# A change to a kernel

A Trainium2 kernel in Tile. Each change is traced through the code before it is run; then its result is given, and at the end why.

## The inputs

From the reference program:

~~~python
D_MODEL = 1024
BATCH = 1
SEQ = 256
DEPTH = 2
GRID_W = 64
CTX_LEN = 256
EPS = 1e-6
ROPE_BASE = 10000.0
Q_BLOCK = 128
F32 = jnp.float32
ML_HEADS = 4
ML_DH = 64
ML_W = ML_HEADS * ML_DH
ML_CHUNK = 128
ML_COLS = 4 * ML_W + 4 * ML_HEADS
MLA_HEADS = 4
MLA_Q_RANK = 192
MLA_KV_RANK = 128
MLA_NOPE = 64
MLA_ROPE = 32
MLA_V = 64
MLA_W = MLA_HEADS * MLA_V
MLA_COLS = MLA_Q_RANK + MLA_KV_RANK + MLA_ROPE
SW_HEADS = 4
SW_KV_HEADS = 2
SW_DH = 64
SW_WINDOW = 128
SW_BLOCK = 128
SW_W = SW_HEADS * SW_DH
SW_COLS = (SW_HEADS + 2 * SW_KV_HEADS) * SW_DH
LRU_W = 256
LRU_BLOCKS = 4
LRU_BW = LRU_W // LRU_BLOCKS
LRU_CONV = 4
LRU_C = 8.0
LRU_COLS = 2 * LRU_W
D_IN = ML_COLS + MLA_COLS + SW_COLS + LRU_COLS
D_MIX = ML_W + MLA_W + SW_W + LRU_W
COL_SPLITS = (ML_COLS, ML_COLS + MLA_COLS, ML_COLS + MLA_COLS + SW_COLS)
D_FF = 2816
N_EXPERTS = 8
TOP_K = 2
D_FF_EXPERT = 3584
kernel_name = 'hybrid_mlstm_mla_swa_rglru_moe_dit'
~~~

The reference program's inputs, by name, type and shape:

~~~text
x: float32 [1, 256, 1024]
c: float32 [1, 1024]
ctx: float32 [1, 256, 1024]
c_ctx: float32 [1024]
ada_w: float32 [2, 1024, 6144]
ada_b: float32 [2, 6144]
norm_mix: float32 [2, 1024]
norm_ffn: float32 [2, 1024]
w_in: float32 [2, 1024, 2416]
w_out: float32 [2, 1024, 1024]
ml_gate_b: float32 [2, 16]
ml_out_norm: float32 [2, 256]
mla_q_norm: float32 [2, 192]
mla_w_uq: float32 [2, 192, 384]
mla_kv_norm: float32 [2, 128]
mla_w_ukv: float32 [2, 128, 512]
mla_q_gain: float32 [2, 96]
mla_k_gain: float32 [2, 96]
sw_q_gain: float32 [2, 64]
sw_k_gain: float32 [2, 64]
sw_sink: float32 [2, 4]
lru_conv_w: float32 [2, 4, 256]
lru_conv_b: float32 [2, 256]
lru_wa: float32 [2, 2, 4, 64, 64]
lru_ba: float32 [2, 2, 256]
lru_wx: float32 [2, 2, 4, 64, 64]
lru_bx: float32 [2, 2, 256]
lru_lam: float32 [2, 2, 256]
ffn_w13: float32 [1, 1024, 5632]
ffn_w2: float32 [1, 2816, 1024]
moe_router: float32 [1, 1024, 8]
moe_router_b: float32 [1, 8]
moe_w13: float32 [1, 8, 1024, 7168]
moe_w2: float32 [1, 8, 3584, 1024]
~~~

## The kernel

This version passes the check below. Parts that the changes do not touch are left out, as marked.

~~~python
from contextlib import ExitStack, contextmanager
from itertools import chain
import numpy as np
import concourse.bass as bass
import concourse.tile as tile
from concourse import mybir
F32 = mybir.dt.float32
F32R = mybir.dt.float32r
I32 = mybir.dt.int32
AF = mybir.ActivationFunctionType
OP = mybir.AluOpType
AX = mybir.AxisListType
PSUM = bass.MemoryType.PSUM
D = 1024
KD = 8
NT = 512
CT, LT = slice(0, 256), slice(256, 512)
SEGS = (CT, LT)
EPS = 1e-6
D_FF = 2816
FE = 3584
NE = 8
FIRST = 0
SLOTS = {7: (128,), 0: (128, 32), 1: (128,), 2: (64,), 3: (64,), 4: (64,), 5: (64,), 6: (32,)}
BEYOND = ((0, 160, 128), (1, 128, 128), (2, 64, 128), (3, 64, 64), (4, 64, 64), (5, 64, 64), (6, 32, 64), (7, 128, 128))
CONST_COLS = {
# ... lines 27 to 31 left out
OFF, SPAN = {}, {}
# ... lines 33 to 39 left out
NCONST = _o
def shape_constants():
    c = np.zeros((128, NCONST), np.float32)
    def put(name, a):
        _, _, o, w = OFF[name]
        c[:a.shape[0], o:o + w] = a
# ... lines 46 to 55 left out
    def rope(dim):
        nf = dim // 4
        fr = (np.float32(10000.0) ** (-np.arange(nf, dtype=np.float32) / np.float32(nf))).astype(np.float32)
        cs = np.ones((4, 128, dim), np.float32)
        sn = np.zeros((4, 128, dim), np.float32)
        for h, q in enumerate((rows, cols)):
            a = q.astype(np.float32)[:, None] * fr[None, :]
            co, si = np.cos(a), np.sin(a)
            o = h * dim // 2
            cs[2:, :, o:o + dim // 2] = np.concatenate([co, co], 1).reshape(2, 128, -1)
            sn[2:, :, o:o + dim // 2] = np.concatenate([-si, si], 1).reshape(2, 128, -1)
        return [x.transpose(1, 0, 2).reshape(128, -1) for x in (cs, sn)]
# ... lines 68 to 71 left out
    put("fold", np.tile(np.eye(32), (4, 1)))
# ... lines 73 to 79 left out
    put("iota", np.tile(np.arange(320), (128, 1)))
    put("idx8", np.tile(np.arange(8), (128, 1)))
    put("rev8", np.tile(8 - np.arange(8), (128, 1)))
    put("tri8", np.tile((np.arange(8)[None, :] < np.arange(8)[:, None]).reshape(1, 64), (128, 1)))
    return c
def overlap(gens, n):
    live = []
    gens = list(gens)
    i = 0
    while gens or live:
        if gens and i % n == 0:
            live.append(gens.pop(0))
        i += 1
        for g in list(live):
            if next(g, live) is live:
                live.remove(g)
        yield
class Parts:
    def __init__(self, tiles, n):
        self.tiles, self.n = tiles, n
    def run(self, k, n):
        return self.tiles[k // self.n][:, k % self.n:k % self.n + n]
    def __getitem__(self, ix):
        _, k, *rest = ix
        return self.tiles[k // self.n][(slice(None), k % self.n, *rest)]
class Net:
    def __init__(self, tc, I, out, dbg=None, stage=99):
        self.tc, self.nc, self.I, self.out, self.dbg, self.stage = tc, tc.nc, I, out, dbg or {}, stage
        self.es = ExitStack()
        self.cp = self.es.enter_context(tc.tile_pool(name="const", bufs=1))
        self.cst = {}
        self.bg, self.aside = [], set()
        self.n = self.nload = self.phase = 0
        self.spare = None
    @contextmanager
    def psum(self, name, **tags):
        with self.tc.tile_pool(name=name, bufs=1, space=PSUM) as self.ps:
            self.banks = tags
            yield
    def dump(self, name, ap, rows=None):
        if name in self.dbg:
            dst = self.dbg[name]
            self.nc.sync.dma_start(dst, ap)
    def C(self, name):
        g, o, _, w = OFF[name]
        return self.cst[g][:, o:o + w]
    def load_consts(self, group, mk):
        a, b = SPAN[group]
        self.cst[group] = mk("c_" + group, (128, b - a))
        (self.nc.scalar if group == "base" else self.nc.sync).dma_start(self.cst[group], self.I["consts"][:, a:b])
    def bank(self, tag="A"):
        self.n += 1
        if tag not in self.banks:
            tag = next(iter(self.banks))
        return self.ps.tile([128, 512], F32, name=f"bank{tag}{self.n}", tag=tag, bufs=self.banks[tag])
    def load_w(self, shape, name, *parts):
        _, K, W = shape
        n = min(K, self.load // W)
        rs = []
        for k in range(0, K, n):
# ... lines 140 to 143 left out
            else:
                r = self.wp.tile([128, m, W], F32, name=name, tag="raw", bufs=self.nraw)
# ... lines 146 to 149 left out
    def split_w(self, raw, shape, name):
        _, K, W = shape
        n = min(K, self.piece // W)
        his, los = [], []
        with self.tc.high_priority(offset=self.ahead):
            for k in range(0, K, n):
                hi = self.wp.tile([128, n, W], F32R, name=name + "h", tag="whi", bufs=self.nhl)
                lo = self.wp.tile([128, n, W], F32R, name=name + "l", tag="wlo", bufs=self.nhl)
# ... lines 158 to 176 left out
    def weights(self, shape, name, src):
        with self.tc.high_priority(offset=self.ahead):
            r = self.load_w(shape, name, (slice(None), src))
        return self.split_w(r, shape, name)
    def setup(self):
        nc, cp, I = self.nc, self.cp, self.I
# ... lines 183 to 188 left out
        self.load_consts("base", lambda n, s: cp.tile(list(s), F32, name=n))
# ... lines 190 to 194 left out
        self.ident = self.C("ident")
        b = self.bank()
        nc.tensor.transpose(b[:, 0:16], p0, self.ident[0:16, 0:16])
        sl = self.sl = self.cp.tile([128, 16], F32, name="sl")
        self.stat = self.mp.tile([128, 8, 32], F32, name="stat")
# ... lines 200 to 208 left out
        self.pc1 = cp.tile([128, 128], F32, name="pc1")
# ... lines 210 to 212 left out
        self.mod = [cp.tile([128, 48, 2], F32, name=f"mod{l}") for l in range(2)]
        self.amod = {}
    def params(self):
        nc, cp, I = self.nc, self.cp, self.I
# ... lines 217 to 230 left out
        self.pc2 = cp.tile([128, 128], F32, name="pc2")
        self.rowp = cp.tile([128, 2, 196], F32, name="rowp")
# ... lines 233 to 244 left out
    def load_x(self):
        nc, cp = self.nc, self.cp
        xs = [cp.tile([128, 4, NT], F32, name=f"xT{k}") for k in range(2)]
        self.xT, self.dead = [xs[k // 4][:, k % 4] for k in range(KD)], xs[1]
        self.ssq = cp.tile([128, NT], F32, name="ssq")
# ... lines 250 to 255 left out
        self.tsq = cp.tile([128, 4], F32, name="tsq")
        part = cp.tile([128, 4, 2], F32, name="tsqp")
# ... lines 258 to 271 left out
        src = self.I["ada_w"][l, :, g * 1024:(g + 1) * 1024].rearrange("(k p) c -> p k c", p=128)
        rs, b = {}, None
        def own(eng):
            return self.tc.issue_after(self.anchor(eng)) if aside else ExitStack()
        def mark(ins):
            if aside:
                self.aside.add(ins.ins.name)
        def load(k):
            r = rs[k] = mk("adaw", (128, 1024))
            with own(nc.sync) if aside else self.tc.high_priority(offset=2000):
                mark(nc.sync.dma_start(r, src[:, k]))
# ... lines 283 to 317 left out
        src = self.I["ada_w"][l, :, n * 512:(n + 1) * 512].rearrange("(k p) c -> p k c", p=128)
# ... lines 319 to 333 left out
        for _ in range(lag):
# ... lines 335 to 343 left out
        for _ in range(lag):
# ... lines 345 to 360 left out
    def beside(self, gen, rate):
        self.bg.append([gen, rate if isinstance(rate, tuple) else (rate, rate), 0.0])
    def anchor(self, eng):
        for i in reversed(self.nc.cur_bb.bb.instructions):
            if i.engine == eng.engine and i.name not in self.aside:
                return i
    def tick(self, n=1.0):
        self.made = self.anchor(self.nc.vector)
        for q in list(self.bg):
            q[2] += q[1][self.phase] * n
            while q[2] >= 1:
                q[2] -= 1
                if next(q[0], self) is self:
                    self.bg.remove(q)
                    break
    def finish(self):
        for q in self.bg:
            for _ in q[0]:
                pass
        self.bg = []
    def scale_mod(self, l, which, ns=2, ks=slice(0, 8)):
        if (l, which) not in self.amod:
            self.amod[l, which] = self.cp.tile([128, 8, 2], F32, name=f"am{l}{which}")
        a = self.amod[l, which][:, ks, 0:ns]
        o, g = 8 + 24 * which, l * 64 + 8 * which
        g = self.pc1[:, g:g + 8][:, ks].unsqueeze(2).to_broadcast([128, ks.stop - ks.start, ns])
        self.nc.vector.scalar_tensor_tensor(a, self.mod[l][:, o:o + 8, 0:ns][:, ks], 1.0, g, op0=OP.add, op1=OP.mult)
# ... lines 388 to 403 left out
    def split_h(self, k, h, mk):
        nc = self.nc
        hi, lo = mk(f"hh{k}", F32R), mk(f"hl{k}", F32R)
        nc.scalar.activation(hi, h, AF.Copy)
        nc.vector.tensor_tensor(lo, h, hi.bitcast(F32), op=OP.subtract)
        self.hh.append(hi)
        self.hl.append(lo)
# ... lines 411 to 446 left out
        def modulated(u):
            self.scale_mod(0, 0, ks=slice(4 * u, 4 * u + 4))
            for k in range(4 * u, 4 * u + 4):
                for s in range(2):
                    v, a, b = xn[k][:, SEGS[s]], self.amod[0, 0][:, k, 1 - s:2 - s], self.mod[0][:, k, 1 - s:2 - s]
                    if s:
                        nc.scalar.activation(v, v, AF.Identity, scale=a, bias=b)
                    else:
                        nc.vector.tensor_scalar(v, v, a, b, op0=OP.mult, op1=OP.add)
                self.split_h(k, xn[k], mk)
        raw = lambda n, sh: self.T4(n, sh) if n == "adaw" else self.T2(n, shape=sh)
        scale, shift = (self.ada(0, g, raw, tag, 0, False) for g, tag in ((1, "C"), (0, "A")))
        for _ in range(8):
# ... lines 460 to 464 left out
        for _ in range(8):
            next(shift)
        for _ in chain(scale, shift):
# ... lines 468 to 471 left out
    def square_x(self, k, c0=0):
        nc = self.nc
        if k == 0:
            nc.scalar.activation(self.ssq[:, c0:], self.xT[k][:, c0:], AF.Square)
            return
        sq = self.wp.tile([128, NT], F32, name="sqx", tag="sqx", bufs=1)
        if k == 7:
            self.sq7 = sq
        for c in SEGS:
            if c.start >= c0:
                nc.scalar.activation(sq[:, c], self.xT[k][:, c], AF.Square)
        if k < 7:
            nc.vector.tensor_tensor(self.ssq[:, c0:], self.ssq[:, c0:], sq[:, c0:], op=OP.add)
    def mm3(self, out, whi, wlo, hhi, hlo, start, stop):
        t = self.nc.tensor
        t.matmul(out, lhsT=whi, rhs=hhi, start=start, stop=False)
        t.matmul(out, lhsT=whi, rhs=hlo, start=False, stop=False)
        t.matmul(out, lhsT=wlo, rhs=hhi, start=False, stop=stop)
    N4, N6 = 5, 4
    def T2(self, name, dt=F32, shape=(128, NT)):
        return self.mp.tile(list(shape), dt, name=name, tag="t2", bufs=self.N2)
    def T4(self, name, shape):
        return self.mp.tile(list(shape), F32, name=name, tag="t4", bufs=self.N4)
    def T6(self, name, shape):
        return self.mp.tile(list(shape), F32, name=name, tag="t6", bufs=self.N6)
    def win_unit(self, l, segs, name):
        W = sum(w for _, _, w in segs)
        with self.tc.high_priority(offset=self.ahead):
            r = self.load_w([128, 8, W], name,
                            *[(slice(o, o + w),
                               self.I["w_in"][l, :, c:c + w].rearrange("(k p) c -> p k c", p=128)) for o, c, w in segs])
        return self.split_w(r, [128, 8, W], name)
    def proj_T(self, w, a, b, c0=0):
        hi, lo = w
        bk = self.bank()
        for k in range(KD):
            self.mm3(bk[0:b - a, c0:], hi[:, k, a:b], lo[:, k, a:b], self.hh[k][:, c0:], self.hl[k][:, c0:],
                     k == 0, k == KD - 1)
        self.tick()
        return bk
    def proj_T2(self, w):
        hi, lo = w
        bs = [self.bank() for _ in range(2)]
        for k in range(KD):
            for c, b in enumerate(bs):
                s = slice(c * 128, c * 128 + 128)
                t, x, y = self.nc.tensor, self.hh[k], self.hl[k]
                t.matmul(b, lhsT=hi[:, k, s], rhs=x, start=(k == 0), stop=False)
                t.matmul(b, lhsT=lo[:, k, s], rhs=x, start=False, stop=False)
                t.matmul(b, lhsT=hi[:, k, s], rhs=y, start=False, stop=(k == KD - 1))
        self.tick(2)
        return bs
    def proj_N(self, w, t, W):
        hi, lo = w
        bk = self.bank()
        T = self.nc.tensor
        s = slice(t * 128, (t + 1) * 128)
        for k in range(KD):
            T.matmul(bk[:, :W], lhsT=self.hh[k][:, s], rhs=hi[:, k, :], start=(k == 0), stop=False)
            T.matmul(bk[:, :W], lhsT=self.hh[k][:, s], rhs=lo[:, k, :], start=False, stop=False)
            T.matmul(bk[:, :W], lhsT=self.hl[k][:, s], rhs=hi[:, k, :], start=False, stop=(k == KD - 1))
        self.tick(0.5)
        return bk
    def emit_y(self, i, y, c0):
        nc = self.nc
        hi, lo = (self.yp(f"y{p}{i}", F32R, (128, NT - c0)) for p in "hl")
        nc.scalar.activation(hi, y[:, c0:], AF.Copy)
        nc.vector.tensor_tensor(lo, y[:, c0:], hi.bitcast(F32), op=OP.subtract)
        self.yh[i], self.yl[i] = hi, lo
    def rstd(self, out, ss, dim):
        V = self.nc.vector
        n = ss.shape[-1]
        x, u = (self.mp.tile([128, n], F32, name=f"nw{i}", tag=f"nw{i}", bufs=2) for i in range(2))
        yi = self.mp.tile([128, n], I32, name="nwi", tag="nwi", bufs=2)
# ... lines 546 to 553 left out
    def tables(self, l):
        nc, mp = self.nc, self.mp
# ... lines 556 to 559 left out
        sw = mp.tile([128, 192], F32, name="gsw")
# ... lines 561 to 565 left out
        self.tab = mp.tile([128, 2, 4, 192], F32, name="tab")
# ... lines 567 to 570 left out
    def mlstm_gates(self, l, gs):
        nc, mp = self.nc, self.mp
# ... lines 573 to 579 left out
        V = nc.vector
# ... lines 581 to 584 left out
        one = self.C("ones")[0:32, 0:1]
        def scan(dst, d0, d1, init, op0, op1):
            V.tensor_tensor_scan(dst[0:32], d0(0, None), d1(0, None), init, op0=op0, op1=op1)
            r = dst[32:64]
            V.tensor_tensor_scan(r[:, CT][:, ::-1], d0(1, CT), d1(1, CT), init, op0=op0, op1=op1)
            V.tensor_tensor_scan(r[:, LT][:, ::-1], d0(1, LT), d1(1, LT), r[:, 0:1], op0=op0, op1=op1)
        def view(t):
            return lambda d, s: t[0:32] if d == 0 else t[32:64, s][:, ::-1]
# ... lines 593 to 602 left out
        self.acol = mp.tile([128, 4, 64], F32, name="acol")
        self.emcol = mp.tile([128, 4, 64], F32, name="emcol")
# ... lines 605 to 609 left out
    def mlstm_consts(self):
        nc, mp = self.nc, self.mp
        self.selr = mp.tile([64, 64], F32R, name="selr")
        self.identr = mp.tile([128, 128], F32R, name="identr")
        self.maskr = mp.tile([128, 2, 2, 128], F32R, name="maskr")
        with self.tc.issue_after(self.made):
            nc.vector.tensor_copy(self.selr, self.ident[0:64, 0:64])
            nc.vector.tensor_copy(self.identr, self.ident)
            for d in range(2):
                for i in range(2):
                    nc.vector.tensor_copy(self.maskr[:, d, i], self.C("mask_b" if d else "mask_f"))
    def mlstm(self, l, full):
        nc, mp = self.nc, self.mp
        V = nc.vector
# ... lines 624 to 639 left out
        def runs(d, s, ts):
            ts = list(ts)
            out = []
            for t in ts:
                if out and out[-1][1] == t:
                    out[-1][1] = t + 1
                else:
                    out.append([t, t + 1])
            return [(a, z, *place[d, s, a]) for a, z in out]
        def decays(h):
            E = Es[h] = [self.T2(f"E{i}") for i in range(len(rows))]
# ... lines 651 to 666 left out
        def products(h):
            E = Es[h]
            hp = slice(64 * (h % 2), 64 * (h % 2) + 64)
            for s in range(4):
                yield
                lo = max(t0, 2 * (s // 2)) * 128
                st = self.bank("B")
                nc.tensor.matmul(st[:, lo:], lhsT=self.kT[h // 2][hp, s * 128:(s + 1) * 128], rhs=self.qT[h // 2][hp, lo:],
                                 start=True, stop=True)
                for d in range(2):
                    for a, z, i, o in runs(d, s, see[d][s]):
                        e = E[i][:, o * 128:(o + z - a) * 128]
                        V.tensor_tensor(e, st[:, a * 128:z * 128], e, op=OP.mult)
        def values(h):
            E = Es[h]
            for d in range(2):
# ... lines 683 to 692 left out
                den = mp.tile([128, nt], F32, name="den", tag="den", bufs=4)
# ... lines 694 to 699 left out
                else:
                    tmp = mp.tile([128, nt, 64], F32, name="htmp", tag="htmp", bufs=2)
# ... lines 702 to 721 left out
        ss = mp.tile([128, nt * 4], F32, name="hss")
# ... lines 723 to 735 left out
    def items(self, i0, full, heads, sink=None):
        return [dict(i0=i0, h=h, head=hd, t=t, w=256 if t < 2 else 512, sink=sink, last=t == 3)
                for h, hd in enumerate(heads) for t in ((0, 1, 2, 3) if full else (2, 3))]
    def attend(self, items, full):
        nc, mp = self.nc, self.mp
        V = nc.vector
        c0 = 0 if full else 256
        obs = {}
        def scores(q):
# ... lines 745 to 753 left out
            nm = mp.tile([128, 4], F32, name="nm", tag="nm", bufs=8)
# ... lines 755 to 761 left out
            P = q["P"] = self.T2("P")
# ... lines 763 to 768 left out
        def turn(q, i):
            w = q["w"]
            b = self.bank("A")
            for s in range(0, w, 128):
                nc.tensor.transpose(b[:, s:s + 128], q["P"][:, s:s + 128], self.ident)
            pt = q["PT"] = self.T2("PT")
            if i % 2:
                nc.scalar.activation(pt[:, :w], b[:, :w], AF.Copy)
            else:
                V.tensor_copy(pt[:, :w], b[:, :w])
        def value(q):
            i0, h, t, w = q["i0"], q["h"], q["t"], q["w"]
            c, p = h // 2, 64 * (h % 2)
            if (i0, c) not in obs:
                obs[i0, c] = self.bank("B")
            ob = obs[i0, c]
            for s in range(w // 128):
                nc.tensor.matmul(ob[p:p + 64, t * 128:(t + 1) * 128], lhsT=q["head"][2](s), rhs=q["PT"][:, s * 128:(s + 1) * 128],
                                 start=(s == 0), stop=(s == w // 128 - 1))
            if q["last"] and p:
                self.emit_y(i0 + c, ob, c0)
        n = len(items)
        for i in range(n + 4):
# ... lines 792 to 797 left out
            yield
    def rope(self, dst, x, parts, t0, nf, tmp):
        nc = self.nc
        nt, nh, w = x.shape[1:]
        pr = lambda a: a.rearrange("p t h (a s f) -> p (t h a) s f", s=2, f=nf)
        nc.scalar.activation(pr(tmp), pr(x)[:, :, ::-1, :], AF.Copy)
        for a, z, o in parts:
            tb = lambda i: self.tab[:, i, t0:t0 + nt, o:o + w].unsqueeze(2).to_broadcast([128, nt, z - a, w])
            nc.gpsimd.tensor_tensor(tmp[:, :, a:z], tmp[:, :, a:z], tb(1), op=OP.mult)
            nc.vector.tensor_tensor(x[:, :, a:z], x[:, :, a:z], tb(0), op=OP.mult)
        nc.vector.tensor_tensor(dst, x, tmp, op=OP.add)
    def mla(self, l, full):
        nc, mp = self.nc, self.mp
        V = nc.vector
# ... lines 812 to 817 left out
        Q = self.T6("Q", (128, nq, 4, 96))
        K = self.T6("K", (128, 4, 4, 96))
# ... lines 820 to 835 left out
        kr = mp.tile([128, 4, 1, 32], F32, name="kr")
        V.tensor_copy(kr.rearrange("p t h c -> p (t h c)"), bk[:, 0:128])
        n1, n2 = 16, nq * 4
        ss = mp.tile([128, n1 + 2 * n2 + 4], F32, name="mss")
# ... lines 840 to 851 left out
        sq = mp.tile([128, 4, 32], F32, name="krsq")
# ... lines 853 to 857 left out
        def bc(a, z, w):
            return ss[:, a:z].unsqueeze(2).to_broadcast([128, z - a, w])
# ... lines 860 to 866 left out
        self.rope(kr, kr, ((0, 1, 160),), 0, 8, mp.tile([128, 4, 1, 32], F32, name="krt"))
        nc.gpsimd.tensor_copy(K[:, :, :, 64:96], kr.to_broadcast([128, 4, 4, 32]))
        yield
        gq = mp.tile([96, 1], F32, name="gq")
# ... lines 871 to 886 left out
    def swa(self, l, full):
        nc, mp = self.nc, self.mp
        V = nc.vector
        t0 = 0 if full else 2
        X = self.swx
        Xv = X.rearrange("p t h c -> p (t h) c")
        ss = mp.tile([128, 24], F32, name="xss")
# ... lines 894 to 898 left out
        V.tensor_tensor(Xv, Xv, ss.unsqueeze(2).to_broadcast([128, 24, 64]), op=OP.mult)
# ... lines 900 to 928 left out
    def lru_params(self, l):
        nc, mp = self.nc, self.mp
# ... lines 931 to 938 left out
        if l == 0:
            lam = self.pc2[:, 52:60]
            t = mp.tile([128, 8], F32, name="lamt")
            self.nsp = self.cp.tile([128, 2, 8], F32, name="nsp")
# ... lines 943 to 950 left out
    def lru_gates(self, l):
        nc, mp = self.nc, self.mp
        V = nc.vector
# ... lines 954 to 975 left out
    def lru_scan(self, l):
        nc, mp = self.nc, self.mp
        V = nc.vector
# ... lines 979 to 1005 left out
    def lru_out(self, full):
        nc = self.nc
        c0 = 0 if full else 256
        cs = slice(c0, NT)
        for c in range(2):
            h = self.hsc[c, 0]
            nc.vector.tensor_tensor(h[:, cs], self.gg[c][:, cs], h[:, cs], op=OP.mult)
    def mixer(self, l, full):
        nc, mp = self.nc, self.mp
        A = nc.scalar.activation
        V = nc.vector
# ... lines 1017 to 1019 left out
        T = self.T2
# ... lines 1021 to 1091 left out
        rs = self.mla_rs = mp.tile([128, 8], F32, name="mrs")
# ... lines 1093 to 1103 left out
        A(self.ckvg, b, AF.Copy, scale=self.pc2[:, 64 + l:65 + l])
# ... lines 1105 to 1142 left out
        for i, _ in enumerate(self.attend(self.todo[2] + self.todo[4], full)):
# ... lines 1144 to 1148 left out
        for _ in m:
            pass
    def w_out(self, l, full):
# ... lines 1152 to 1154 left out
        def part(u, k0, k1, start, stop):
            src = self.I["w_out"][l, k0 * 128:k1 * 128, u * 256:(u + 1) * 256]
            hi, lo = self.weights([128, k1 - k0, 256], "wo", src.rearrange("(k p) c -> p k c", p=128))
            for j in range(2):
# ... lines 1159 to 1161 left out
                for k in range(k0, k1):
                    s = slice(j * 128, j * 128 + 128)
                    self.mm3(bs[m][:, q0:], hi[:, k - k0, s], lo[:, k - k0, s], self.yh[k], self.yl[k],
                             start and k == k0, stop and k == k1 - 1)
                if start:
                    self.tick()
# ... lines 1168 to 1179 left out
    def ffn(self, l, fp):
        nc = self.nc
        w13, w2 = self.I["ffn_w13"][0], self.I["ffn_w2"][0]
        for f0, nf in ((0, 8), (8, 8), (16, 6)):
            uh, ul = [], []
            for p in range(nf // 2):
                c = (f0 + 2 * p) * 128
                bs = []
                for o, n in ((0, "wa"), (D_FF, "wg")):
                    hi, lo = self.weights([128, 8, 256], n, w13[:, o + c:o + c + 256].rearrange("(k p) c -> p k c", p=128))
                    if not bs and f0 + p == 0:
                        bs = self.proj_T2((hi, lo))
                        continue
                    for j in range(2):
                        s = slice(j * 128, j * 128 + 128)
                        b = self.bank()
                        for k in range(KD):
                            self.mm3(b, hi[:, k, s], lo[:, k, s], self.hh[k], self.hl[k], k == 0, k == KD - 1)
                        bs.append(b)
                        self.tick()
                for j in range(2):
                    sg = fp.tile([128, NT], F32, name="sg", tag="sg", bufs=2)
                    nc.scalar.activation(sg, bs[2 + j], AF.Silu)
                    u = fp.tile([128, NT], F32, name="u", tag="u", bufs=2)
                    nc.vector.tensor_tensor(u, bs[j], sg, op=OP.mult)
                    hi = fp.tile([128, NT], F32R, name="uh", tag="uT", bufs=18)
                    lo = fp.tile([128, NT], F32R, name="ul", tag="uT", bufs=18)
# ... lines 1207 to 1220 left out
                        c = SEGS[sg]
                        nc.vector.scalar_tensor_tensor(self.xT[m][:, c], b[:, c], self.mod[l][:, 40 + m, 1 - sg:2 - sg],
                                                       self.xT[m][:, c], op0=OP.mult, op1=OP.add)
                    if f0 == 16:
                        self.square_x(m)
                    self.tick(0.7)
    U2 = 22
    def S2(self, name, dt=F32, shape=(128, NT)):
        return self.mp.tile(list(shape), dt, name=name, tag="u2", bufs=self.U2)
    def sm(self, name, shape, dt=F32):
        return self.mp.tile(list(shape), dt, name=name)
    def router(self, mp):
        nc = self.nc
        mk = lambda n, sh, dt=F32: mp.tile(list(sh), dt, name=n)
        rt, self.rb, self.rw = mk("rt", (128, 8, 8)), mk("rb", (128, 8)), mk("rw", (128, 8, 16), F32R)
        s = self.I["moe_router_b"]
        nc.sync.dma_start(rt, self.I["moe_router"][0].rearrange("(k p) e -> p k e", p=128))
        nc.sync.dma_start(self.rb, bass.AP(tensor=s.tensor, offset=s.offset, ap=[[0, 128], [1, 8]]))
        self.load_consts("moe", mk)
        nc.scalar.activation(self.rw[:, :, 0:8], rt, AF.Copy)
        nc.vector.tensor_tensor(self.rw[:, :, 8:16], rt, self.rw[:, :, 0:8].bitcast(F32), op=OP.subtract)
    def route(self):
        nc = self.nc
        V = nc.vector
        lg = self.sm("lg", (128, 2, 8))
        rw, rb = self.rw, self.rb
        b = self.bank()
        for k in range(KD):
            nc.tensor.matmul(b[0:16, 0:256], lhsT=rw[:, k], rhs=self.hh[k], start=(k == 0), stop=False)
            nc.tensor.matmul(b[0:8, 0:256], lhsT=rw[:, k, 0:8], rhs=self.hl[k], start=False, stop=(k == KD - 1))
        lt = self.sm("lt", (16, 256))
        nc.scalar.activation(lt, b[0:16, 0:256], AF.Copy)
        b = self.bank()
        for t in range(2):
            nc.tensor.transpose(b[:, t * 16:t * 16 + 16], lt[:, t * 128:(t + 1) * 128], self.ident[0:16, 0:16])
        yield
        b8 = lambda a: a.unsqueeze(1).to_broadcast([128, 2, 8])
        c8 = lambda a: a.unsqueeze(2).to_broadcast([128, 2, 8])
        b = b[:, 0:32].rearrange("p (t i e) -> p t i e", i=2, e=8)
        V.tensor_tensor(lg, b[:, :, 0], b8(rb), op=OP.add)
# ... lines 1261 to 1265 left out
        for i in range(2):
            V.tensor_reduce(m[:, i], lg, axis=AX.X, op=OP.max)
            V.tensor_tensor(tm, lg, c8(m[:, i]), op=OP.is_equal)
            V.tensor_tensor(tm, tm, b8(rev), op=OP.mult)
            V.tensor_reduce(mx, tm, axis=AX.X, op=OP.max)
            V.tensor_tensor(oh[i], b8(rev), c8(mx), op=OP.is_equal)
            if i == 0:
                V.scalar_tensor_tensor(lg, oh[0], -3.0e38, lg, op0=OP.mult, op1=OP.add)
# ... lines 1274 to 1278 left out
        V.tensor_tensor(g[:, 1], g[:, 1], g[:, 0], op=OP.mult)
        inf = self.inf = self.sm("inf", (128, 3, 2, 8))
        V.tensor_tensor(inf[:, 0], oh[0], oh[1], op=OP.add)
        yield
        b = self.bank()
        ones = self.C("ones")
        mk = inf[:, 0]
        for t in range(2):
            nc.tensor.matmul(b[:, 0:8], lhsT=ones, rhs=mk[:, t], start=(t == 0), stop=(t == 1))
# ... lines 1288 to 1301 left out
        r1, r2 = self.sm("r1", (128, 8, 8)), self.sm("r2", (128, 8, 8))
        ce = key.unsqueeze(2).to_broadcast([128, 8, 8])
        cf = key.unsqueeze(1).to_broadcast([128, 8, 8])
        V.tensor_tensor(r1, cf, ce, op=OP.is_equal)
        V.tensor_tensor(r1, r1, self.C("tri8").rearrange("p (a b) -> p a b", b=8), op=OP.mult)
        V.tensor_tensor(r2, cf, ce, op=OP.is_gt)
# ... lines 1308 to 1311 left out
        ro = self.sm("ro", (128, 8, 8))
        V.tensor_tensor(ro, ix.unsqueeze(2).to_broadcast([128, 8, 8]), rank.unsqueeze(1).to_broadcast([128, 8, 8]),
                        op=OP.is_equal)
        pk = self.sm("pk", (128, 16))
        V.tensor_tensor(r1, ro, ix.unsqueeze(1).to_broadcast([128, 8, 8]), op=OP.mult)
        V.tensor_reduce(pk[:, 0:8], r1, axis=AX.X, op=OP.add)
        V.tensor_tensor(r1, ro, cnt.unsqueeze(1).to_broadcast([128, 8, 8]), op=OP.mult)
        V.tensor_reduce(pk[:, 8:16], r1, axis=AX.X, op=OP.add)
        for a, z, n in ((0, 1, 160.0), (1, 2, 128.0), (2, 6, 64.0), (6, 7, 32.0), (7, 8, 128.0)):
# ... lines 1321 to 1327 left out
        self.pi = pi
        self.inf = self.sm("infr", (128, 3, 2, 8))
        rr = self.sm("rr", (128, 2, 8, 8))
        for i in range(3):
            V.tensor_tensor(rr, inf[:, i].unsqueeze(2).to_broadcast([128, 2, 8, 8]),
                            ro.unsqueeze(1).to_broadcast([128, 2, 8, 8]), op=OP.mult)
            V.tensor_reduce(self.inf[:, i], rr, axis=AX.X, op=OP.add)
        yield
    def tokens(self):
        nc = self.nc
        self.ht = [[self.sm(f"ht{p}{t}", (128, D), F32R) for t in range(2)] for p in range(2)]
        for t in range(2):
            if t:
                yield
            c = slice(t * 128, t * 128 + 128)
            for p, src in enumerate((self.hh, self.hl)):
                for hf in range(2):
                    b = self.bank()
                    for k in range(4):
                        nc.tensor.transpose(b[:, k * 128:(k + 1) * 128], src[4 * hf + k][:, c].bitcast(F32), self.ident)
                    d = self.ht[p][t][:, hf * 512:(hf + 1) * 512]
                    nc.scalar.activation(d, b, AF.Copy)
        yield
        bs = []
        for t in range(2):
            c = slice(256 + t * 128, 384 + t * 128)
            for hf in range(2):
                b = self.bank()
                for k in range(4):
                    nc.tensor.transpose(b[:, k * 128:(k + 1) * 128], self.xT[4 * hf + k][:, c], self.ident)
                bs.append(b)
        self.acc = [self.xT[0:2], self.xT[2:4]]
        for i, b in enumerate(bs):
            nc.scalar.activation(self.acc[i // 2][i % 2], b, AF.Copy)
        yield
    def gather(self, blocks, col=None):
        nc = self.nc
        W = sum(n for _, _, n in blocks if n == 128)
        G = self.mp.tile([128, 2, 256], F32R, name="G", tag="G", bufs=1)
        o = 0
        res = []
        for r, base, n in blocks:
            q = r if col is None else col
            for t in range(2):
                nc.vector.tensor_scalar(G[:, t, o:o + n], self.C("iota")[:, base:base + n], self.inf[:, 1, t, q:q + 1],
                                        self.inf[:, 0, t, q:q + 1], op0=OP.is_equal, op1=OP.mult)
            gt = self.mp.tile([128, 256], F32R, name="GT", tag="GT", bufs=5)
            b = self.bank()
            for t in range(2):
                src = G[:, t, o:o + n].bitcast(F32)
                if n < 128:
                    g2 = self.mp.tile([128, 128 // n, n], F32, name="g2", tag="g2", bufs=2)
                    nc.vector.tensor_copy(g2, src.unsqueeze(1).to_broadcast([128, 128 // n, n]))
                    src = g2.rearrange("p a b -> p (a b)")
                nc.tensor.transpose(b[:, t * 128:(t + 1) * 128], src, self.ident)
            nc.scalar.activation(gt, b[:, 0:256], AF.Copy)
            if n < 128:
                x = self.mp.tile([128, 8, n], F32, name="xl", tag="xl", bufs=2)
                b = self.bank()
                for k in range(KD):
                    for i in range(2):
                        for t in range(2):
                            nc.tensor.matmul(b[:, n * k:n * k + n], lhsT=self.ht[i][t][:, k * 128:(k + 1) * 128], rhs=G[:, t, o:o + n],
                                             start=(i + t == 0), stop=(i + t == 2))
                nc.scalar.activation(x, b[:, 0:8 * n].rearrange("p (k s) -> p k s", k=KD), AF.Copy)
            else:
                x = self.mp.tile([128, 8, 2, 128], F32R, name="xe", tag="xe", bufs=1)
            res.append(dict(r=r, o=o, n=n, gt=gt, x=x))
            o += n
        for k in range(KD if W else 0):
            b = self.bank()
            bv = b.rearrange("p (i s) -> p i s", i=2)
            for i in range(2):
                for t in range(2):
                    nc.tensor.matmul(bv[:, i, 0:W], lhsT=self.ht[i][t][:, k * 128:(k + 1) * 128], rhs=G[:, t, 0:W],
                                     start=(t == 0), stop=(t == 1))
            for i, q in enumerate(q for q in res if q["n"] == 128):
                src, dst = bv[:, :, q["o"]:q["o"] + 128], q["x"][:, k]
                if (k + i) % 2:
                    nc.scalar.activation(dst, src, AF.Copy)
                else:
                    nc.vector.tensor_copy(dst, src)
        return res
    def which(self, r):
        return bass.ds(self.reg[r], 1) if r < NE - 1 else slice(FIRST, FIRST + 1)
    def products(self, bl, out, x, w, start, stop):
        t = self.nc.tensor
        n = bl["n"]
        if n == 128:
            hi, lo = w
            for j, b in enumerate(out):
                c = slice(512 * j, 512 * j + 512)
                t.matmul(b, lhsT=x[0], rhs=hi[:, c], start=start, stop=False)
                t.matmul(b, lhsT=x[0], rhs=lo[:, c], start=False, stop=False)
                t.matmul(b, lhsT=x[1], rhs=hi[:, c], start=False, stop=stop)
            return
        h = w.shape[-1] * n // 128
        for s in range(128 // n):
            t.matmul(out[0][n * s:n * s + n, 0:h], lhsT=x, rhs=w[:, s * h:(s + 1) * h], start=start, stop=stop)
    def tile_of(self, blocks, out, x, src, early, start, stop):
        _, K, W = src.shape
        if early is None:
            with self.tc.high_priority(offset=self.ahead):
                r = self.load_w([128, K, W], "w", (slice(None), src))
        else:
            r = early
        for bl in blocks:
            if bl["n"] < 128:
                for k in range(K):
                    self.products(bl, out[id(bl)], x(bl, k), r.tiles[0][:, k], start and k == 0, stop and k == K - 1)
        if any(bl["n"] == 128 for bl in blocks):
            hi, lo = self.split_w(r, [128, K, W], "w")
            for bl in blocks:
                if bl["n"] == 128:
                    for k in range(K):
                        self.products(bl, out[id(bl)], x(bl, k), (hi[:, k], lo[:, k]), start and k == 0, stop and k == K - 1)
    def turn(self, blocks, c, w):
        nc = self.nc
        for bl in blocks:
            n = bl["n"]
            for j, u in enumerate(bl.pop("t")):
                m = 4 if n == 128 else w * n // 128 // 128
                b = self.bank()
                for f in range(m):
                    nc.tensor.transpose(b[:, f * 128:(f + 1) * 128], u[:, f * 128:(f + 1) * 128], self.ident)
                bv = b[:, 0:128 * m].rearrange("p (f s) -> p f s", f=m)
                if n == 128:
                    hi, lo = self.S2("uh", F32R, (128, 4, 128)), self.S2("ul", F32R, (128, 4, 128))
                    nc.scalar.activation(hi, bv, AF.Copy)
                    nc.vector.tensor_tensor(lo, bv, hi.bitcast(F32), op=OP.subtract)
                    bl.setdefault("u", []).append((hi, lo))
                    continue
                if "u" not in bl:
                    bl["u"] = self.mp.tile([128, 28, n], F32, name=f"ut{n}", tag=f"ut{n}", bufs=64 // n)
                dst = bl["u"][:, c // 128:(c + w) // 128].rearrange("p (s f) x -> p s f x", f=m)
                nc.scalar.activation(dst, bv.rearrange("p f (s x) -> p s f x", x=n), AF.Copy)
    def expert(self, blocks, last=False):
        nc = self.nc
        V = nc.vector
        r = blocks[0]["r"]
        e = self.which(r)
        w13, w2 = self.I["moe_w13"][0][e], self.I["moe_w2"][0][e]
        channels = lambda a: a.rearrange("o (k p) c -> p (o k) c", p=128)
        todo = None
        i = 0
        for c in range(0, FE, 1024):
# ... lines 1474 to 1503 left out
            todo = c, w
        out = {id(bl): [self.bank() for _ in range(max(1, bl["n"] // 64))] for bl in blocks}
        def inner(f):
            def x(bl, k):
                if bl["n"] == 128:
                    hi, lo = bl["u"][(f + k) // 4]
                    return hi[:, (f + k) % 4], lo[:, (f + k) % 4]
                return bl["u"][:, f + k]
            return x
        for q in range(14):
            src = channels(w2[:, q * 256:(q + 1) * 256])
            if last and q == 13:
                for k in range(2):
                    self.tile_of(blocks, out, inner(2 * q + k), src[:, k:k + 1], None, False, k == 1)
            else:
                self.tile_of(blocks, out, inner(2 * q), src, None, q == 0, q == 13)
            if q == 0:
                self.turn(blocks, *todo)
            if q == 13:
                self.scale(blocks, out, last)
            yield
    def scale(self, blocks, out, last):
        nc = self.nc
        V = nc.vector
        for bl in blocks:
            n = bl["n"]
            h = min(512, 8 * n)
            for c, y in enumerate(out[id(bl)]):
                yg = self.S2("yg")
                if n == 128:
# ... lines 1534 to 1538 left out
                parts = (yg,)
                if not last:
                    parts = self.S2("yh", F32R), self.S2("yl", F32R)
                    nc.scalar.activation(parts[0][:, 0:h], yg[:, 0:h], AF.Copy)
# ... lines 1543 to 1545 left out
    def scatter(self):
        nc = self.nc
        for bl, parts, h, pieces in self.late:
            r = bl["r"]
            for p, c in pieces:
                for t in range(2):
                    b = self.bank()
                    for i, y in enumerate(parts):
                        g = bl["gt"][p, t * 128:(t + 1) * 128]
                        nc.tensor.matmul(b[:, 0:h], lhsT=g if len(parts) == 2 else g.bitcast(F32), rhs=y[p, 0:h], start=(i == 0),
                                         stop=(i == len(parts) - 1))
                    a = self.acc[t][c // 512][:, c % 512:c % 512 + h]
                    nc.vector.scalar_tensor_tensor(a, b[:, 0:h], self.inf[:, 2, t, r:r + 1], a, op0=OP.mult, op1=OP.add)
        self.late = []
    def blocks(self, r):
        return [(r, sum(SLOTS[r][:i]), n) for i, n in enumerate(SLOTS[r])]
    def lights(self, ranks, bl):
        for i, r in enumerate(ranks):
            nxt = None
            for j, _ in enumerate(self.expert(bl, i == len(ranks) - 1)):
                if j == 33 and i + 1 < len(ranks):
                    nxt = self.gather(self.blocks(ranks[i + 1]))
                yield
            bl = nxt
    def moe(self):
        nc = self.nc
        self.late = []
        route, tokens = self.route(), self.tokens()
        for g in (route, tokens, route, tokens, route):
            next(g)
        a = self.gather(self.blocks(7), FIRST)
        next(route)
        few = self.blocks(6)
        for j, _ in enumerate(self.expert(a)):
            if j == 4:
                next(tokens)
                self.spare = self.dead
            if j == 33:
                a = self.gather(self.blocks(0) + few)
                big, few = a[:-len(few)], a[-len(few):]
        light = self.lights((6, 5, 4, 3, 2), few)
        done = 0
        for r, total in ((0, 104), (1, 204)):
            start = done
            for j, _ in enumerate(self.expert(big)):
                if j == 33 and r == 0:
                    second = self.gather(self.blocks(1))
                while done < start + (total - start) * (j + 1) // 42:
                    next(light)
                    done += 1
            big = second
        self.scatter()
        for _ in light:
            pass
        more = nc.values_load(self.pi[0:1, 8:9], min_val=0, max_val=1,
                              skip_runtime_bounds_check_because="a comparison's result")
        self.scatter()
        self.store()
        with self.tc.If(more > 0):
            for b in BEYOND:
                for _ in self.expert(self.gather([b])):
                    pass
            self.scatter()
            self.store()
    def store(self):
        for c in range(2):
            for t in range(2):
                self.nc.sync.dma_start(self.out[t * 128:(t + 1) * 128, c * 512:(c + 1) * 512], self.acc[t][c])
    def halves(self):
        open_ = {}
        def mk(name, dt):
            kind = name.rstrip("01234567"), dt
            if kind in open_:
                return open_.pop(kind)[:, 256:512]
            t = self.S2(name, dt)
            open_[kind] = t
            return t[:, 0:256]
        return mk
    def elsewhere(self, i):
        ts = [self.S2("pre", F32, (128, 1, 512)) for _ in range(4)]
        o = (FE if i % 8 < 4 else 0) + i // 8 * 1024
        for q, t in enumerate(ts):
            k, c = i % 4 * 2 + q // 2, o + q % 2 * 512
            self.nc.sync.dma_start(t[:, 0], self.I["moe_w13"][0][FIRST, k * 128:(k + 1) * 128, c:c + 512])
        return ts
    def ffn_h(self, fp):
        return lambda n, dt: fp.tile([128, NT], dt, name=n, tag="t2", bufs=21)
    def run(self):
        tc, nc = self.tc, self.nc
        pool = tc.tile_pool
        self.nraw, self.nhl, self.load, self.piece, self.ahead = 3, 4, 1024, 512, 800
        right = dict(bufs=1, side="right")
        with pool(name="weights", **right) as self.wp:
            with pool(name="mix0", bufs=1) as self.mp, self.psum("pmix0", A=4, B=3, C=1):
# ... lines 1640 to 1642 left out
                self.g2row = self.cp.tile([128, D], F32, name="g2row")
                self.first_h(self.T2)
                with self.tc.issue_after(self.anchor(nc.sync)):
                    nc.sync.dma_start(self.g2row, bass.AP(tensor=s.tensor, offset=s.offset + 6 * D + 5 * D, ap=[[0, 128], [1, D]]))
                def mk(nm, sh):
                    return self.mp.tile(list(sh), F32, name=nm, tag=nm, bufs={"adaw": 4, "adar": 1}[nm])
# ... lines 1649 to 1655 left out
            with pool(name="ffn0", bufs=1) as fp, pool(name="ffn0s", bufs=1) as self.mp, self.psum("pffn", A=7, C=1):
                self.make_h(0, 1, self.ffn_h(fp))
                mk = lambda nm, sh=(128, NT): fp.tile(list(sh), F32, name=nm, tag=nm,
# ... lines 1659 to 1664 left out
            with pool(name="y1", **right) as yp, self.psum("pmix1", A=4, B=4):
                with pool(name="mix1", bufs=1) as self.mp:
                    self.N2, self.yp = 33, lambda n, dt, sh: yp.tile(list(sh), dt, name=n)
# ... lines 1668 to 1679 left out
def kernel(**inputs):
# ... lines 1681 to 1685 left out
    I = {k: nc.dram_tensor(f"in_{k}_dram", a.shape, mybir.dt.from_np(a.dtype), kind="ExternalInput").ap()
         for k, a in arrays.items()}
    out = nc.dram_tensor("out_0_dram", (256, D), F32, kind="ExternalOutput").ap()
# ... lines 1689 to 1693 left out
~~~

## The check

Each version is built for the chip and then run in the instruction-level simulator with its race detector on. The run must end, and the outputs must be finite and agree with the reference within bounds. A version can fail by a data race, a semaphore race, a deadlock, NaN or inf, wrong values, a read of memory that it has not written, or a refusal by the build. The simulator fills memory that was never written with NaN and refuses most reads of bytes that still belong to an earlier tile. Tile gives a tile its slot at its first write; tiles of one tag take their slots in the order in which the code first writes them, while other ready work may be reordered; a deadlock over slots is found when the kernel is built.

## Change 1, to the kernel above

~~~diff
--- before.py
+++ after.py
@@ -1224,7 +1224,7 @@
                     if f0 == 16:
                         self.square_x(m)
                     self.tick(0.7)
-    U2 = 22
+    U2 = 21
     def S2(self, name, dt=F32, shape=(128, NT)):
         return self.mp.tile(list(shape), dt, name=name, tag="u2", bufs=self.U2)
     def sm(self, name, shape, dt=F32):
@@ -1361,53 +1361,56 @@
             nc.scalar.activation(self.acc[i // 2][i % 2], b, AF.Copy)
         yield
     def gather(self, blocks, col=None):
-        nc = self.nc
-        W = sum(n for _, _, n in blocks if n == 128)
-        G = self.mp.tile([128, 2, 256], F32R, name="G", tag="G", bufs=1)
+        res = []
+        for _ in self.gathering(blocks, res, col):
+            pass
+        return res
+    def gathering(self, blocks, res, col=None):
+        nc = self.nc
+        high = lambda: self.tc.high_priority(offset=600)
+        W = sum(n for _, _, n in blocks)
         o = 0
-        res = []
-        for r, base, n in blocks:
-            q = r if col is None else col
-            for t in range(2):
-                nc.vector.tensor_scalar(G[:, t, o:o + n], self.C("iota")[:, base:base + n], self.inf[:, 1, t, q:q + 1],
-                                        self.inf[:, 0, t, q:q + 1], op0=OP.is_equal, op1=OP.mult)
-            gt = self.mp.tile([128, 256], F32R, name="GT", tag="GT", bufs=5)
-            b = self.bank()
-            for t in range(2):
-                src = G[:, t, o:o + n].bitcast(F32)
-                if n < 128:
-                    g2 = self.mp.tile([128, 128 // n, n], F32, name="g2", tag="g2", bufs=2)
-                    nc.vector.tensor_copy(g2, src.unsqueeze(1).to_broadcast([128, 128 // n, n]))
-                    src = g2.rearrange("p a b -> p (a b)")
-                nc.tensor.transpose(b[:, t * 128:(t + 1) * 128], src, self.ident)
-            nc.scalar.activation(gt, b[:, 0:256], AF.Copy)
-            if n < 128:
-                x = self.mp.tile([128, 8, n], F32, name="xl", tag="xl", bufs=2)
+        with high():
+            G = self.mp.tile([128, 2, 256], F32R, name="G", tag="G", bufs=2)
+            for r, base, n in blocks:
+                q = r if col is None else col
+                for t in range(2):
+                    nc.vector.tensor_scalar(G[:, t, o:o + n], self.C("iota")[:, base:base + n], self.inf[:, 1, t, q:q + 1],
+                                            self.inf[:, 0, t, q:q + 1], op0=OP.is_equal, op1=OP.mult)
+                gt = self.mp.tile([128, 256], F32R, name="GT", tag="GT", bufs=5)
                 b = self.bank()
-                for k in range(KD):
-                    for i in range(2):
-                        for t in range(2):
-                            nc.tensor.matmul(b[:, n * k:n * k + n], lhsT=self.ht[i][t][:, k * 128:(k + 1) * 128], rhs=G[:, t, o:o + n],
-                                             start=(i + t == 0), stop=(i + t == 2))
-                nc.scalar.activation(x, b[:, 0:8 * n].rearrange("p (k s) -> p k s", k=KD), AF.Copy)
-            else:
-                x = self.mp.tile([128, 8, 2, 128], F32R, name="xe", tag="xe", bufs=1)
-            res.append(dict(r=r, o=o, n=n, gt=gt, x=x))
-            o += n
-        for k in range(KD if W else 0):
-            b = self.bank()
-            bv = b.rearrange("p (i s) -> p i s", i=2)
-            for i in range(2):
                 for t in range(2):
-                    nc.tensor.matmul(bv[:, i, 0:W], lhsT=self.ht[i][t][:, k * 128:(k + 1) * 128], rhs=G[:, t, 0:W],
-                                     start=(t == 0), stop=(t == 1))
-            for i, q in enumerate(q for q in res if q["n"] == 128):
-                src, dst = bv[:, :, q["o"]:q["o"] + 128], q["x"][:, k]
-                if (k + i) % 2:
-                    nc.scalar.activation(dst, src, AF.Copy)
-                else:
-                    nc.vector.tensor_copy(dst, src)
-        return res
+                    src = G[:, t, o:o + n].bitcast(F32)
+                    if n < 128:
+                        g2 = self.mp.tile([128, 128 // n, n], F32, name="g2", tag="g2", bufs=2)
+                        nc.vector.tensor_copy(g2, src.unsqueeze(1).to_broadcast([128, 128 // n, n]))
+                        src = g2.rearrange("p a b -> p (a b)")
+                    nc.tensor.transpose(b[:, t * 128:(t + 1) * 128], src, self.ident)
+                nc.scalar.activation(gt, b[:, 0:256], AF.Copy)
+                x = self.mp.tile([128, 8, n], F32, name="xl", tag="xl", bufs=2) if n < 128 else \
+                    self.mp.tile([128, 8, 2, 128], F32R, name="xe", tag="xe", bufs=1)
+                res.append(dict(r=r, o=o, n=n, gt=gt, x=x))
+                o += n
+        yield
+        for k in range(KD):
+            with high():
+                b = self.bank()
+                bv = b.rearrange("p (i s) -> p i s", i=2)
+                for i in range(2):
+                    for t in range(2):
+                        nc.tensor.matmul(bv[:, i, 0:W], lhsT=self.ht[i][t][:, k * 128:(k + 1) * 128], rhs=G[:, t, 0:W],
+                                         start=(t == 0), stop=(t == 1))
+                for i, q in enumerate(res):
+                    src, dst = bv[:, :, q["o"]:q["o"] + q["n"]], q["x"][:, k]
+                    if q["n"] < 128:
+                        nc.scalar.activation(dst, src[:, 0], AF.Copy)
+                        nc.vector.tensor_tensor(dst, dst, src[:, 1], op=OP.add)
+                    elif k % 2:
+                        nc.scalar.activation(dst, src, AF.Copy)
+                    else:
+                        nc.vector.tensor_copy(dst, src)
+            if k % 2 and k < KD - 1:
+                yield
     def which(self, r):
         return bass.ds(self.reg[r], 1) if r < NE - 1 else slice(FIRST, FIRST + 1)
     def products(self, bl, out, x, w, start, stop):
@@ -1563,9 +1566,14 @@
         for i, r in enumerate(ranks):
             nxt = None
             for j, _ in enumerate(self.expert(bl, i == len(ranks) - 1)):
-                if j == 33 and i + 1 < len(ranks):
-                    nxt = self.gather(self.blocks(ranks[i + 1]))
+                if j == 29 and i + 1 < len(ranks):
+                    nxt = []
+                    g = self.gathering(self.blocks(ranks[i + 1]), nxt)
+                if j >= 29 and j % 2 and nxt is not None:
+                    next(g, None)
                 yield
+            for _ in g if nxt else ():
+                pass
             bl = nxt
     def moe(self):
         nc = self.nc
@@ -1580,16 +1588,22 @@
             if j == 4:
                 next(tokens)
                 self.spare = self.dead
-            if j == 33:
-                a = self.gather(self.blocks(0) + few)
-                big, few = a[:-len(few)], a[-len(few):]
+            if j == 29:
+                a = []
+                g = self.gathering(self.blocks(0) + few, a)
+            if j >= 29 and j % 2:
+                next(g, None)
+        big, few = a[:-len(few)], a[-len(few):]
         light = self.lights((6, 5, 4, 3, 2), few)
         done = 0
         for r, total in ((0, 104), (1, 204)):
             start = done
             for j, _ in enumerate(self.expert(big)):
-                if j == 33 and r == 0:
-                    second = self.gather(self.blocks(1))
+                if j == 29 and r == 0:
+                    second = []
+                    g = self.gathering(self.blocks(1), second)
+                if j >= 29 and j % 2 and r == 0:
+                    next(g, None)
                 while done < start + (total - start) * (j + 1) // 42:
                     next(light)
                     done += 1
~~~

### Trace

1. Hunks in order.
 - `U2 = 22` becomes 21. The tag "u2" loses one [128, 512] fp32 slot.
 - `gather` becomes a wrapper that drains `gathering`. Inside, G has bufs 1 → 2, `W` now sums every block, and the work is in `high_priority(offset=600)`. The private matmuls for n < 128 are replaced by the shared bank `bv`, with an ACT copy plus a DVE add. There are yields after the setup and after k = 1, 3, 5.
 - `lights` starts its generator at j = 29, steps it on odd j, and drains it at the end.
 - `moe` does the same for experts 7 and 0. The split of `a` moves after the loop.

2. Space. One u2 slot is 512·4 = 2048 bytes per partition. One extra G is 2·256·4 = 2048 bytes. The two cancel exactly, and xl, xe, GT and g2 keep their bufs. The pool total is unchanged.

3. Do the generator steps finish before `x` is used? An expert's w2 loop yields 14 times. The counts 42 and `(0, 104), (1, 204)` fit 42 yields per expert, with the w13 part at j = 0..27 and w2 at j = 28..41. `gathering` does setup on the 1st `next`, k 0,1 on the 2nd, k 2,3 on the 3rd, k 4,5 on the 4th, and k 6,7 then end on the 5th. Odd j gives 29, 31, 33, 35, 37. At 39 and 41 `next(g, None)` returns None. All eight k are written four trips before the expert ends, so `a` holds three entries when `a[:-len(few)]` is taken, and `few` still has length 1 there. In `lights` the extra drain `for _ in g if nxt else ()` finds nothing left. For the last rank `nxt` is None and the loop runs over `()`. `second` is complete before `big = second`. At r = 1 the `r == 0` term stops both new lines.

4. Name `g` in `moe`: the earlier `for g in (route, tokens, ...)` leaves a generator in `g`, but j = 29 rebinds it before the first `next(g, None)` at the same j. The `g` in `lights` is local to that generator, so the two never mix.

5. New arithmetic for the small blocks. Formerly one group summed ht[0]·G and ht[1]·G. Now `bv[:, i, 0:W]` holds i = 0 and i = 1 as separate groups, each with start at t = 0 and stop at t = 1. For ranks 0 and 6, W = 128 + 32 + 32 = 192, so columns 0..191 and 256..447 of one 512-column bank are written. Does the second start harm the first half? The Trainium skill's page on PSUM says the first matmul's flag clears bits over the whole bank, not data. The i = 0 group is already finished by then, and PE matmuls land in issue order, so its values survive. The copy then takes `src[:, 0]` and the add takes `src[:, 1]`: xl = hi part + lo part, which is the same sum in fp32.

6. Operand legality. `tensor_tensor(dst, dst, src[:, 1])` has one SBUF input and one PSUM input, within the limit of one PSUM tensor. Shapes are [128, n] on both sides (n = 32 or 64). `dst` is F32 and was written by the ACT copy just before; that is a dependence between engines on a tile, which Tile orders. ACT and DVE also read the same bank, but the DVE add needs the ACT output, and Tile serializes pairs of engines on one bank. For n = 128, `src` is [128, 2, 128] against `q["x"][:, k]` of [128, 2, 128], as before. The rhs `G[:, t, 0:W]` is fully written: o runs 0, 128, 160, ending at 192 = W.

7. xe has one buffer. Rank 0's xe is first written at j = 31 of expert 7, and expert 7's xe is read in the w13 part, ended by j = 27. Rank 1's xe is written from j = 31 of expert 0, likewise after. The releasing reads come earlier in the code, so the slot frees.

8. xl has two slots. The order is rank 0's 32-block, rank 6, then 5, 4, 3, 2. Rank 5's is first written at light index 31, when big is near j = 12 and still holds rank 0's. Rank 6's own reads ended at light index 27, so its slot is free. Rank 4's is written at light index 42 + 31 = 73, after big's j = 28. Two suffice.

9. Does the moved start change an order? At big j = 28 done is 104·29//42 = 71, so light indices 0..70 have run. At big j = 29 rank 1's G and GT are written, then light index 71 (rank 5's j = 29) writes rank 4's. Formerly rank 4 came first: 75 is below 104·33//42 = 81. The two gatherings now interleave: G of rank 1 is live to big j = 37, G of rank 4 to light index 79. That is two G tiles, and bufs is 2. The previous G (rank 5) ended at index 37, and the next is at index 113. No third G overlaps.

10. GT has five slots. At that point rank 0's two, rank 5's, then ranks 1 and 4 make five, provided ranks 7 and 6 have been scattered. The calls to `scatter` inside `expert` are in left-out lines. The set is the same in either order of the pair, and the earlier start is only four steps, long after an expert's first steps.

11. Banks: each gathering holds one bank for one k and evacuates it in the same step, before any yield. No bank stays open across a yield, so the interleaving adds no long holder. The high-priority instructions cannot overtake in the slot order, since first writes of the tag follow the code.

12. U2 = 21. Visible holders for a 128-block are 7 (hi, lo) pairs of `turn` = 14, and `scale` then needs yg plus (yh, yl) per bank. A light block's `u` lies in "ut", so it adds few. Early on, `halves` packs the 16 halves of `hh` and `hl` into 8 tiles, and each `elsewhere` call takes 4. Whether the peak is 21 or 22 depends on left-out lines of `expert`, `run` and `make_h`; it cannot be formed. No u2 allocation moves in this diff.

13. BEYOND blocks use `gather`, drained at once inside the `If`. W is 128 or 64, and `high_priority` is already used inside that body by `tile_of`. No new hazard shows there.

14. Weighing. No printed line leads to a fault. The riskiest new access is the two half-bank groups and the add that follows; it closes on `start=(t == 0), stop=(t == 1)` with the i loop outside. The interleaved G is closed by `bufs=2`. The remaining doubt is a slot deadlock over "u2" with 21 slots, which the printed lines cannot settle. The forecast is a pass.

Verdict before the run: it passes the check (chance of passing: 77 in 100).

### Result

The version passed the check.

## Why change 1 passed

A near version deadlocked:

~~~text
DeadlockException: Deadlock detected!
Tile G_12203 (needed by I-12204, InstTensorScalarPtr from kernel.py::1378) is waiting for a slot of tag 'G' (without tag= or offset=, a tile's tag is its name) of pool 'moe' (bufs=1); all of that tag's slots are held by G_12188.
If the tiles on a line above must be live at the same time, raise bufs= for their tag or give some of them another tag.
  line 1703, in kernel: with tile.TileContext(nc) as tc:
~~~

From that version to this one:

~~~diff
--- before.py
+++ after.py
@@ -1225,5 +1225,5 @@
                         self.square_x(m)
                     self.tick(0.7)
-    U2 = 22
+    U2 = 21
     def S2(self, name, dt=F32, shape=(128, NT)):
         return self.mp.tile(list(shape), dt, name=name, tag="u2", bufs=self.U2)
@@ -1372,5 +1372,5 @@
         o = 0
         with high():
-            G = self.mp.tile([128, 2, 256], F32R, name="G", tag="G", bufs=1)
+            G = self.mp.tile([128, 2, 256], F32R, name="G", tag="G", bufs=2)
             for r, base, n in blocks:
                 q = r if col is None else col
~~~

The change could most easily have broken at tag "G". `gathering` writes G before its first `yield` and still reads `rhs=G[:, t, 0:W]` up to k = 7, four steps later. Two such generators overlap.

At expert 0's j = 28, 104·29//42 = 71 light steps are done. At j = 29 rank 1's G is written, and in the same trip light step 71 = 42 + 29 starts rank 4's gathering and writes its G. Rank 1's G is needed until j = 37 and rank 4's until light step 79. Rank 5's ended at step 37 and the next begins at 113, so two slots suffice: `name="G", tag="G", bufs=2`.

The near version had `bufs=1`. Its message says that G_12203 waits for a slot of tag 'G' held by G_12188. The message names no ranks. The close ids make rank 4 waiting on rank 1 likely, since only that pair starts in one trip. The holder's remaining reads are written after the waiter's first write, in matmuls that write later tiles of the same bank tag than the transposes that need the waiter, so its slot is not freed in time.

The rule comes from the message: tiles live at the same time need separate slots. The old kernel was safe with one because `gather` finished all reads of G before returning.

The trace in hindsight. The forecast was right. Step 9 decided it: it puts the G tiles of ranks 1 and 4 in one trip and counts two live, no third. The near version's message bears this out. Recounted: 104·29//42 = 71, 42 + 29 = 71, 42 + 37 = 79, 2·42 + 29 = 113. No step that bears on the verdict is false. Step 1's "does the same" is loose, since `moe` has no final drain; step 3's count shows that none is needed there.

Step 14 ranks the two half-bank groups as the riskiest access; G was riskier, though that step closes it too. Step 10 (when `scatter` frees GT) and step 12 (the peak of "u2") rested on left-out lines, as did the 42 yields of step 3 in part. The pass settles for the build that five GT slots and 21 "u2" slots suffice. It settles nothing about a chip.

To carry over. When a function that fills and reads a tile becomes a generator stepped beside others, list which instances are suspended at once and compare that count with `bufs` of each tag whose tile is read after a `yield`.
